# A change to a kernel

A Trainium2 kernel in Tile for eight cores. Each change is traced through the code before it is run; then its result is given, and at the end why.

## The inputs

From the reference program:

~~~python
D_MODEL = 1024
BATCH = 1
SEQ = 256
DEPTH = 1
N_HEADS_ATTN = 8
HEAD_DIM = 64
ATTN_WIDTH = N_HEADS_ATTN * HEAD_DIM
MOBA_BLOCK = 256
MOBA_TOPK = 3
Q_CHUNK = 32
ROPE_THETA = 500000.0
ROT_DIM = HEAD_DIM // 4
CONV_WIDTH = 512
CONV_K = 3
N_BRANCH = 2
IN_COLS = 3 * ATTN_WIDTH + 3 * CONV_WIDTH + N_BRANCH * D_MODEL
N_GROUPS = 4
EXPERTS_PER_GROUP = 8
N_EXPERTS = N_GROUPS * EXPERTS_PER_GROUP
TOPK_IN_GROUP = 2
D_EXPERT = 512
MOE_BLOCK = 128
N_MOD = 6
EPS = 1e-6
kernel_name = "hybrid_moba_shortconv_hmoe_block"
_drawn_inputs = setup_float32
def setup_float32(seed: int = 0) -> dict:
    key = jax.random.key(0)
    ks = jax.random.split(key, 24)
    L, D = DEPTH, D_MODEL
    f32 = jnp.float32
    nrm = lambda k, shape, s: jax.random.normal(k, shape, f32) * s
    return {
        "x": nrm(ks[0], (BATCH, SEQ, D), 1.0),
        "c": nrm(ks[1], (BATCH, D), 1.0),
        "w_ada": nrm(ks[2], (L, D, N_MOD * D), 0.5 * D ** -0.5),
        "b_ada": nrm(ks[3], (L, N_MOD * D), 0.02),
        "g_norm1": 1.0 + nrm(ks[4], (L, D), 0.02),
        "g_norm2": 1.0 + nrm(ks[5], (L, D), 0.02),
        "w_in": nrm(ks[6], (L, D, IN_COLS), D ** -0.5),
        "g_q": 1.0 + nrm(ks[7], (L, HEAD_DIM), 0.02),
        "g_k": 1.0 + nrm(ks[8], (L, HEAD_DIM), 0.02),
        "conv_w": nrm(ks[9], (L, CONV_K, CONV_WIDTH), CONV_K ** -0.5),
        "conv_b": nrm(ks[10], (L, CONV_WIDTH), 0.02),
        "w_pa": nrm(ks[11], (L, ATTN_WIDTH, D), ATTN_WIDTH ** -0.5),
        "w_pb": nrm(ks[12], (L, CONV_WIDTH, D), CONV_WIDTH ** -0.5),
        "w_o": nrm(ks[13], (L, D, D), D ** -0.5),
        "w_rg": nrm(ks[14], (L, D, N_GROUPS), D ** -0.5),
        "b_rg": nrm(ks[15], (L, N_GROUPS), 0.01),
        "w_re": nrm(ks[16], (L, D, N_EXPERTS), D ** -0.5),
        "b_re": nrm(ks[17], (L, N_EXPERTS), 0.01),
        "w1": nrm(ks[18], (L, N_EXPERTS, D, D_EXPERT), D ** -0.5),
        "w3": nrm(ks[19], (L, N_EXPERTS, D, D_EXPERT), D ** -0.5),
        "w2": nrm(ks[20], (L, N_EXPERTS, D_EXPERT, D), D_EXPERT ** -0.5),
    }
def setup_float32(seed=0):
    import zlib
    import numpy as np
    out = dict(_drawn_inputs(seed))
    spreads = {}
    factors = {'g_norm1': 5.427,
     'g_norm2': 27.151,
     'g_q': 64.0,
     'g_k': 64.0,
     'conv_b': 54.474,
     'b_rg': 200.0,
     'b_re': 64.0}
    for name, (base, spread) in spreads.items():
        noise = np.random.default_rng([zlib.crc32(name.encode()), seed]).standard_normal(out[name].shape)
        drawn = base * np.exp(spread * noise) if base else spread * noise
        out[name] = __import__('jax').numpy.asarray(drawn.astype(out[name].dtype))
    for name, factor in factors.items():
        out[name] = (out[name] * factor).astype(out[name].dtype)
    return out
def setup_inputs():
    return {k: jnp.asarray(v).astype(jnp.bfloat16) for k, v in setup_float32(0).items()}
~~~

## The kernel

This version passes the check below. Parts that the changes do not touch are left out, as marked.

~~~python
import numpy as np
import concourse.bass as bass
import concourse.tile as tile
from concourse import mybir
ALL = ("core_a", "core_b", "hbm")
BF = mybir.dt.bfloat16
F16 = mybir.dt.float16
F32 = mybir.dt.float32
AF = mybir.ActivationFunctionType
ALU = mybir.AluOpType
AX = mybir.AxisListType
EPS = 1e-6
CAP = 32
PIECES = ((0, 512), (512, 256), (768, 256))
WIN = 6
ET = mybir.EngineType
ENGINES = (ET.Pool, ET.Activation, ET.PE, ET.DVE, ET.SP)
GROUPS = [list(range(8))]
def input_shard_spec():
    return {
        "w_ada": (None, None, ALL),
        "b_ada": (None, ALL),
# ... lines 23 to 33 left out
def _const_tables():
    p = np.arange(128)
    pos = np.arange(256, dtype=np.float32)
    inv = (np.float32(500000.0) ** (-np.arange(0, 16, 2, dtype=np.float32) / np.float32(16))).astype(np.float32)
    ang = pos[:, None] * inv[None, :]
    cos, sin = np.cos(ang).astype(np.float32), np.sin(ang).astype(np.float32)
    c4 = np.repeat(cos.reshape(2, 128, 1, 8), 2, axis=2).transpose(1, 0, 2, 3).reshape(128, 32)
    s4 = np.repeat(sin.reshape(2, 128, 1, 8), 2, axis=2).transpose(1, 0, 2, 3).reshape(128, 32)
    jcol = (p % 32 + 1).astype(np.float32)[:, None]
    iota = np.broadcast_to(np.arange(1, 33, dtype=np.float32)[None], (128, 32))
    return np.ascontiguousarray(np.concatenate([c4, s4, jcol, iota], axis=1).astype(np.float32))
def kernel(tc, ins, outs):
    nc = tc.nc
# ... lines 47 to 50 left out
    with (tc.sbuf_pool(name="sb", bufs=1) as sb, tc.psum_pool(name="ps", bufs=4) as ps,
          tc.psum_pool(name="ph", bufs=4) as ph):
        def T(shape, dt, name):
            return sb.tile(shape, dt, name=name)
        early = tc.sbuf_pool(name="early", bufs=1)
        early_p = early.__enter__()
        def TE(shape, dt, name):
            return early_p.tile(shape, dt, name=name)
        def P(shape, dt, name):
            return ps.tile(shape, dt, name=name, tag="bank")
        def PH(shape, dt, name):
            return ph.tile(shape, dt, name=name, tag="hold")
        class Ordered:
            def __init__(self, engine):
                self.engine = engine
            def __getattr__(self, name):
                f = getattr(self.engine, name)
                def call(*args, **kwargs):
                    i = f(*args, **kwargs)
                    self.last = tc.keep_in_program_order(i)
                    return i
                return call
        sp = Ordered(nc.sync)
        dma = sp.dma_start
        vec = Ordered(nc.vector)
        act = Ordered(nc.scalar)
        pool = nc.gpsimd
        pe = Ordered(nc.tensor)
        mm = pe.matmul
        tr = pe.transpose
        def after(i, j):
            tc.add_manual_dep(i.ins, j.ins.name,
                              mybir.DependencyInfo(mybir.DependencyClass.Sync, mybir.DependencyReason.DATA),
                              reason="order of loads")
        def pow2(m):
            vec.tensor_scalar(m, m, 1e-30, None, op0=ALU.max)
            vec.tensor_scalar(m.bitcast(mybir.dt.int32), m.bitcast(mybir.dt.int32), 0x7F800000, None, op0=ALU.bitwise_and)
        act.preload_act_table_set("natural_log_exp_and_others")
        rows = T([14, 128], BF, "rows")
        rowsg = T([16, 128], BF, "rowsg")
        xt = TE([128, 2, 1024], BF, "xt")
        wada = TE([128, 8, 768], BF, "wada")
        wada_v = ins["w_ada"][0].rearrange("(k p) c -> p k c", p=128)
        win = TE([128, 8, 640], BF, "win")
        win_v = ins["w_in"][0].rearrange("(k p) c -> p k c", p=128)
        grow = T([1, 128], BF, "grow")
        crow = T([4, 128], BF, "crow")
        con = T([128, table.shape[1]], F32, "con")
        wro = T([128, 36], BF, "wro")
        wr = T([128, 8, 36], BF, "wr")
        def load_win64(j):
            return dma(out=win[:, :, 64 * j:64 * j + 64], in_=win_v[:, :, bass.ds(pid * 64 + 512 * j, 64)])
        def load_wada(i):
            return dma(out=wada[:, 2 * i:2 * i + 2, :], in_=wada_v[:, 2 * i:2 * i + 2, :])
# ... lines 105 to 121 left out
        dma(out=crow[3:4, 64:128], in_=ins["conv_b"][0:1, :])
        identf = T([128, 128], F32, "identf")
        identb = T([128, 128], BF, "identb")
        identh = T([128, 128], F16, "identh")
        idown = T([128, 16], BF, "idown")
        pool.memset(identf[:], 0.0)
        pool.affine_select(out=identf[:], in_=identf[:], compare_op=ALU.not_equal, fill=1.0, base=0,
                           pattern=[[-1, 128]], channel_multiplier=1)
        vec.tensor_copy(identb[:], identf[:])
        vec.tensor_copy(identh[:], identf[:])
        vec.tensor_copy(idown[:], identf[:, bass.ds(pid * 16, 16)])
        trib = T([128, 128], BF, "trib")
        pool.memset(trib[:], 0.0)
        pool.affine_select(out=trib[:], in_=trib[:], compare_op=ALU.is_ge, fill=-1e30, base=0,
                           pattern=[[-1, 128]], channel_multiplier=1)
        UO = T([128, 256], BF, "UO")
        pool.memset(UO[:], 1.0)
        pool.affine_select(out=UO[:, 0:128], in_=UO[:, 0:128], compare_op=ALU.is_ge, fill=0.0, base=0,
                           pattern=[[1, 128]], channel_multiplier=-1)
        onesb = T([128, 128], BF, "onesb")
        pool.memset(onesb[:], 1.0)
        onesf = T([128, 32], F32, "onesf")
        pool.memset(onesf[:], 1.0)
        epsc = T([128, 1], F32, "epsc")
        pool.memset(epsc[:], EPS)
        X = T([32, 32, 32], BF, "X")
        pool.tensor_copy(X[:], identf[0:32, 0:32].unsqueeze(2).to_broadcast([32, 32, 32]))
        u = T([128, 258], F32, "u")
        pool.memset(u[64:128, 0:2], 0.0)
        Wc = T([128, 8, 256], BF, "Wc")
        mod_s = T([128, 6], F32, "mod_s")
        mod = T([128, 8, 6], F32, "mod")
        yas = T([16, 4, 256], BF, "yas")
        yb2 = T([128, 256], F16, "yb2")
        ybs = T([16, 1032], F16, "ybs")
        YAB = T([128, 2, 1032], F16, "YAB")
        YA = YAB[:, 0, 0:1024].bitcast(BF)
        YB = YAB[:, 1]
        PP = T([128, 4, 8, 130], F16, "PP")
        part = [PP[:, i] for i in range(2)]
        PR = [PP[:, 2 + i] for i in range(2)]
        FR = [T([128, 8, 128], F32, "FR%d" % i) for i in range(2)]
        h2t = T([32, 1024], BF, "h2t")
        x1t = T([32, 1024], BF, "x1t")
        cw = T([32, 36], F32, "cw")
        H2 = T([128, 2, 1024], BF, "H2")
        CW = T([128, 2, 36], F32, "CW")
        X1S = T([128, 2, 128], BF, "X1S")
        NP = range(len(PIECES))
        ys = [T([128, w], BF, "ys%d" % n) for n, (_, w) in enumerate(PIECES)]
        YR = [T([128, 8, w // 8], BF, "YR%d" % n) for n, (_, w) in enumerate(PIECES)]
        os_ = [T([128, 2, w // 8], BF, "os%d" % n) for n, (_, w) in enumerate(PIECES)]
        OA = [T([128, 2, 8, w // 8], BF, "OA%d" % n) for n, (_, w) in enumerate(PIECES)]
        L = slice(0, 64)
        H = slice(64, 128)
        with tc.collective(replica_groups=GROUPS,
                           shared_outs=[t[:] for t in (mod, wr, H2, CW, X1S, *FR, *YR, *OA)] + [YA, YB, *PR],
                           sems=16) as cc:
            s_mod, s_w, s_b, s_a, s_p0, s_p1, s_h, s_c, s_x, s_y0, s_y1, s_y2, s_o0, s_o1, s_o2, s_f = cc.sems
            bc = cc.remote_dma_broadcast_einops
            colp = P([128, 14], BF, "colp")
            tr(colp[:], rows[:], identb[0:14, 0:14])
            cols = T([128, 30], F32, "cols")
            vec.tensor_copy(cols[:, 0:14], colp[:])
            th = T([128, 8], F32, "th")
            act.activation(th[:], cols[:, 0:8], AF.Exp, scale=-1.0)
            vec.tensor_scalar(th[:], th[:], 1.0, None, op0=ALU.add)
            vec.reciprocal(th[:], th[:])
            sc = T([128, 8], F16, "sc")
            vec.tensor_mul(sc[:], cols[:, 0:8], th[:])
            ss = T([128, 2], F32, "ss")
            rst = T([128, 2], F32, "rst")
            xn = TE([128, 2, 1024], F16, "xn")
            tp = [PH([128, 4, 256], F16, "tp%d" % g) for g in range(2)]
            for t in range(2):
                act.activation(Wc[:, 0:4, :].rearrange("p a b -> p (a b)"), xt[:, t, :], AF.Square, accum_out=ss[:, t:t + 1])
                act.activation(rst[:, t:t + 1], ss[:, t:t + 1], AF.Ln, scale=1.0 / 1024, bias=epsc[:])
                act.activation(rst[:, t:t + 1], rst[:, t:t + 1], AF.Exp, scale=-0.5)
                vec.tensor_scalar(xn[:, t, :], xt[:, t, :], rst[:, t:t + 1], None, op0=ALU.mult)
            modp = P([128, 6], F32, "modp")
            def modp_mm(k):
                for i in range(6):
                    m = mm(modp[:, i:i + 1], lhsT=wada[:, k, 128 * i:128 * i + 128], rhs=sc[:, k:k + 1],
                           start=(k == 0 and i == 0), stop=(k == 7), skip_group_check=True)
                return m
            def x_tr(t):
                for k in range(8):
                    tr(tp[k // 4][:, k % 4, 128 * t:128 * t + 128], xn[:, t, 128 * k:128 * k + 128], identh[:])
            modp_mm(0)
            modp_mm(1)
# ... lines 212 to 219 left out
            vec.tensor_add(mod_s[:], modp[:], cols[:, 8:14])
            i1 = bc(mod[:], mod_s[:], remote_sem=s_mod, repeat="R p f -> S p R f")
            iw = bc(wr[:], wro[:], remote_sem=s_w, repeat="R p f -> S p R f")
            after(dma(out=con[:], in_=con_d[:]), gate)
            for j in (5, 4):
                load_win64(j)
            for j in (1, 0):
                dma(out=win[:, :, 384 + 128 * j:512 + 128 * j],
                    in_=win_v[:, :, bass.ds(pid * 128 + 3072 + 1024 * j, 128)])
            wpab = T([128, 2, 4, 128], BF, "wpab")
            dma(out=wpab[:, 1], in_=ins["w_pb"][0].rearrange("(q a) c -> q a c", a=4))
            brow = T([1, 36], BF, "brow")
            dma(out=brow[:, 0:4], in_=ins["b_rg"][0:1, :])
# ... lines 233 to 236 left out
            def wload(out_, in_):
                i = dma(out=out_, in_=in_)
                if len(last) >= WIN:
                    after(i, last[-WIN])
                last.append(i)
# ... lines 242 to 262 left out
            grp = P([128, 128], F32, "grp")
            mm(grp[:], lhsT=onesb[0:1, :], rhs=grow[:], start=True, stop=True)
            grb = T([128, 2, 64], F32, "grb")
            act.copy(grb[:], grp[:].rearrange("p (a d) -> p a d", a=2))
            cc.wait_inc(s_mod, i1, acquire=[mod[:]])
            modf = mod[:].rearrange("p r f -> p (r f)")
            A1 = T([128, 8], F32, "A1")
            vec.scalar_tensor_tensor(A1[:], modf[:, 8:16], 1.0, cols[:, 14:22], op0=ALU.add, op1=ALU.mult)
            hT = TE([128, 8, 256], F16, "hT")
            KO = (0, 4, 1, 5, 2, 6, 3, 7)
            for k in KO:
                if k >= 4:
                    act.activation(hT[:, k, :], tp[k // 4][:, k % 4, :], AF.Identity, scale=A1[:, k:k + 1], bias=modf[:, k:k + 1])
                else:
                    vec.tensor_scalar(hT[:, k, :], tp[k // 4][:, k % 4, :], A1[:, k:k + 1], modf[:, k:k + 1],
                                      op0=ALU.mult, op1=ALU.add)
            A2 = T([128, 8], F32, "A2")
            vec.scalar_tensor_tensor(A2[:], modf[:, 32:40], 1.0, cols[:, 22:30], op0=ALU.add, op1=ALU.mult)
            qkvp = P([128, 2, 192], F32, "qkvp")
            for k in KO:
                for t in range(2):
                    mm(qkvp[:, t, :], lhsT=hT[:, k, 128 * t:128 * t + 128], rhs=win[:, k, 0:192],
                       start=(k == 0 and t == 0), stop=(k == 7), skip_group_check=True)
            cvx = PH([128, 2, 256], F32, "cvx")
            cvb = PH([128, 256], F32, "cvb")
            for k in range(8):
                for (a_, j) in ((0, 0), (1, 2)):
                    mm(cvx[H, a_, :], lhsT=win[:, k, 192 + 64 * j:256 + 64 * j], rhs=hT[:, k, :],
                       start=(k == 0 and a_ == 0), stop=(k == 7), skip_group_check=True)
            qk_ps = qkvp[:, :, 0:128].rearrange("p t (a d) -> p t a d", a=2)
            sq = T([128, 2, 2, 64], F32, "sq")
            act.activation(sq[:], qk_ps, AF.Square)
            qg = T([128, 2, 2, 64], F32, "qg")
            vec.tensor_mul(qg[:], qk_ps, grb[:].unsqueeze(1).to_broadcast([128, 2, 2, 64]))
            qss = T([128, 4], F32, "qss")
            vec.tensor_reduce(qss[:], sq[:].rearrange("p t a d -> p (t a) d"), axis=AX.X, op=ALU.add)
            rq = T([128, 2, 2], F32, "rq")
            rqf = rq[:].rearrange("p t a -> p (t a)")
# ... lines 301 to 304 left out
            rb = T([128, 4, 2, 8], F32, "rb")
            c4v = c4.rearrange("p (f d) -> p f d", f=4).unsqueeze(2).to_broadcast([128, 4, 2, 8])
            s4v = s4.rearrange("p (f d) -> p f d", f=4).unsqueeze(2).to_broadcast([128, 4, 2, 8])
            vec.tensor_mul(ra[:], q16, c4v)
            vec.tensor_mul(rb[:], q16, s4v)
            vec.tensor_sub(q16[:, :, 0, :], ra[:, :, 0, :], rb[:, :, 1, :])
            vec.tensor_add(q16[:, :, 1, :], ra[:, :, 1, :], rb[:, :, 0, :])
            kr = T([128, 2, 64], F32, "kr")
            vec.tensor_mul(kr[:], qg[:, :, 1, :], rq[:, :, 1:2].to_broadcast([128, 2, 64]))
            rq8 = T([128, 2], F32, "rq8")
            vec.tensor_scalar(rq8[:], rq[:, :, 0], 0.125, None, op0=ALU.mult)
            xbs = T([128, 256], F32, "xbs")
            act.copy(xbs[H], cvx[H, 0, :])
            ccp = P([128, 4], BF, "ccp")
            tr(ccp[H, :], crow[:, 64:128], identb[0:4, 0:4])
            cc4 = T([128, 4], F32, "cc4")
            vec.tensor_copy(cc4[H], ccp[H])
            qT_p = P([64, 256], F32, "qT_p")
            kT_p = P([64, 256], F32, "kT_p")
            for t in range(2):
                tr(qT_p[:, 128 * t:128 * t + 128], qg[:, t, 0, :], identf[:])
            for t in range(2):
                tr(kT_p[:, 128 * t:128 * t + 128], kr[:, t, :], identf[:])
            qT = T([64, 256], F32, "qT")
            kT = T([64, 256], F32, "kT")
            act.copy(qT[:], qT_p[:])
            vec.tensor_copy(kT[:], kT_p[:])
            scp = P([128, 3, 128], F32, "scp")
            mm(scp[:, 0, :], lhsT=identb[:], rhs=trib[:], start=True, stop=False, skip_group_check=True)
            mm(scp[:, 2, :], lhsT=identb[:], rhs=trib[:], start=False, stop=False, skip_group_check=True)
            mm(scp[:, 0, :], lhsT=qT[:, 0:128], rhs=kT[:, 0:128], start=False, stop=True, skip_group_check=True)
            mm(scp[:, 1:3, :], lhsT=qT[:, 128:256], rhs=kT[:], start=False, stop=True, skip_group_check=True)
            y0 = T([128, 256], F32, "y0")
            yb = T([128, 256], F32, "yb")
            vec.tensor_mul(u[H, 2:258], cvx[H, 1, :], xbs[H])
            vec.tensor_scalar(y0[H], u[H, 2:258], cc4[H, 2:3], cc4[H, 3:4], op0=ALU.mult, op1=ALU.add)
            vec.scalar_tensor_tensor(y0[H], u[H, 1:257], cc4[H, 1:2], y0[H], op0=ALU.mult, op1=ALU.add)
            vec.scalar_tensor_tensor(y0[H], u[H, 0:256], cc4[H, 0:1], y0[H], op0=ALU.mult, op1=ALU.add)
            for k in range(8):
                mm(cvb[H], lhsT=win[:, k, 256:320], rhs=hT[:, k, :], start=(k == 0), stop=(k == 7))
            gtp = PH([128, 2, 256], F32, "gtp")
            for j in (1, 0):
                for k in range(8):
                    mm(gtp[:, j, :], lhsT=win[:, k, 384 + 128 * j:512 + 128 * j], rhs=hT[:, k, :],
                       start=(k == 0 and j == 1), stop=(k == 7), skip_group_check=True)
            early.__exit__(None, None, None)
            late = tc.sbuf_pool(name="late", bufs=1, reuse_waits="tile")
            late_p = late.__enter__()
            W2 = late_p.tile([128, 4, 4, 1024], BF, name="W2")
            for (c0, cw_) in PIECES:
                for f2 in range(2):
                    for e in range(4):
                        v = ins["w2"][0, e].rearrange("(k p) f -> p k f", p=128)
                        for i in range(cw_ // 256):
                            wd = 2 // (cw_ // 256)
                            wload(W2[:, e, 2 * f2 + wd * i:2 * f2 + wd * i + wd, c0:c0 + cw_], v[:, 2 * f2 + wd * i:2 * f2 + wd * i + wd, c0:c0 + cw_])
            vsb = T([128, 2, 64], BF, "vsb")
            act.copy(vsb[:], qkvp[:, :, 128:192])
            nmx = T([128, 2], F32, "nmx")
            vec.tensor_reduce(nmx[:, 0:1], scp[:, 0, :], axis=AX.X, op=ALU.max, negate=True)
            vec.tensor_reduce(nmx[:, 1:2], scp[:, 1:3, :].rearrange("p a k -> p (a k)"), axis=AX.X, op=ALU.max, negate=True)
            vec.tensor_mul(nmx[:], nmx[:], rq8[:])
            pex = T([128, 3, 128], F32, "pex")
            den = T([128, 2], F32, "den")
            pn = T([128, 3, 128], BF, "pn")
            act.activation(pex[:, 0, :], scp[:, 0, :], AF.Exp, scale=rq8[:, 0:1], bias=nmx[:, 0:1], accum_out=den[:, 0:1])
            act.activation(pex[:, 1:3, :], scp[:, 1:3, :], AF.Exp, scale=rq8[:, 1:2], bias=nmx[:, 1:2], accum_out=den[:, 1:2])
            vec.tensor_mul(yb[H], y0[H], cvb[H])
            ysc = T([128, 2], F32, "ysc")
            vec.tensor_reduce(ysc[H, 0:1], yb[H], axis=AX.X, op=ALU.max, apply_absolute_value=True)
            pow2(ysc[H, 0:1])
            vec.reciprocal(ysc[H, 1:2], ysc[H, 0:1])
            vec.tensor_scalar(yb2[H], yb[H], ysc[H, 1:2], None, op0=ALU.mult)
            ysp = P([16, 4], F32, "ysp")
            for a in range(4):
                mm(ysp[:, a:a + 1], lhsT=identf[H, 64 + a:128:4], rhs=ysc[H, 0:1], start=True, stop=True)
            ybp = [P([16, 2, 256], F32, "ybp%d" % i) for i in range(2)]
            for a in range(4):
                mm(ybp[a // 2][:, a % 2, :], lhsT=identh[H, 64 + a:128:4], rhs=yb2[H], start=True, stop=True)
            act.copy(ybs[:, 1024:1032].bitcast(F32), ysp[:])
            for i in range(2):
                act.copy(ybs[:, 512 * i:512 * i + 512], ybp[i][:].rearrange("p a t -> p (a t)"))
            ib = bc(YB, ybs[:], remote_sem=s_b, repeat="R p f -> S (R p) f")
            vec.reciprocal(den[:], den[:])
            vec.tensor_scalar(pn[:, 0, :], pex[:, 0, :], den[:, 0:1], None, op0=ALU.mult)
            vec.tensor_scalar(pn[:, 1:3, :], pex[:, 1:3, :], den[:, 1:2], None, op0=ALU.mult)
            pT_p = P([128, 3, 128], BF, "pT_p")
            for b in range(3):
                tr(pT_p[:, b, :], pn[:, b, :], identb[:])
            pT = T([128, 3, 128], BF, "pT")
            vec.tensor_copy(pT[:], pT_p[:])
            for i in range(2):
                yap = P([16, 2, 256], F32, "yap")
                for a in (2 * i, 2 * i + 1):
                    v0, v1 = (vsb[:, t, a:64:4] for t in range(2))
                    mm(yap[:, a % 2, 0:128], lhsT=v0, rhs=pT[:, 0, :], start=True, stop=True)
                    mm(yap[:, a % 2, 128:256], lhsT=v0, rhs=pT[:, 1, :], start=True, stop=False)
                    mm(yap[:, a % 2, 128:256], lhsT=v1, rhs=pT[:, 2, :], start=False, stop=True)
                (act.copy if i == 0 else vec.tensor_copy)(yas[:, 2 * i:2 * i + 2, :], yap[:])
            ia = bc(YA, yas[:].rearrange("p a t -> p (a t)"), remote_sem=s_a, repeat="R p f -> S (R p) f")
            gt = T([128, 2, 256], F32, "gt")
            for j in (1, 0):
# ... lines 407 to 411 left out
            vec.tensor_copy(wrf[:], wr[:])
            browf = T([1, 36], F32, "browf")
            vec.tensor_copy(browf[:], brow[:])
            shb = T([128, 8, 32], F32, "shb")
            vec.tensor_copy(shb[:], modf[:, 24:32].unsqueeze(2).to_broadcast([128, 8, 32]))
            lbp = P([32, 36], F32, "lbp")
            for k in range(8):
                mm(lbp[:], lhsT=shb[:, k, :], rhs=wrf[:, k, :], start=(k == 0), stop=False)
            mm(lbp[:], lhsT=onesf[0:1, :], rhs=browf[:], start=False, stop=True)
            lb = T([32, 36], F32, "lb")
            act.copy(lb[:], lbp[:])
            cc.wait_inc(s_b, ib, acquire=[YB])
            wpbs = T([128, 4, 128], BF, "wpbs")
            vec.tensor_mul(wpbs[:], wpab[:, 1], YB[:, 1024:1032].bitcast(F32).unsqueeze(2).to_broadcast([128, 4, 128]))
            pb = P([128, 256], F32, "pb")
            for a in range(4):
                mm(pb[:], lhsT=wpbs[:, a, :], rhs=YB[:, 256 * a:256 * a + 256], start=(a == 0), stop=(a == 3))
            mb = T([128, 256], F32, "mb")
            mbh = T([128, 256], BF, "mbh")
            mbl = T([128, 256], BF, "mbl")
            ma = T([128, 256], BF, "ma")
            vec.tensor_mul(mb[:], gt[:, 1, :], pb[:])
            vec.tensor_copy(mbh[:], mb[:])
            vec.tensor_sub(mbl[:], mb[:], mbh[:])
            cc.wait_inc(s_a, ia, acquire=[YA])
            pa = P([128, 256], F32, "pa")
            for a in range(4):
                mm(pa[:], lhsT=wpab[:, 0, a, :], rhs=YA[:, 256 * a:256 * a + 256], start=(a == 0), stop=(a == 3))
            vec.tensor_mul(ma[:], gt[:, 0, :], pa[:])
            ip = []
            ga1 = modf[:, 16:24]
            gs = T([128, 8], F32, "gs")
            for g in range(2):
                pps = []
                for k in range(4 * g, 4 * g + 4):
                    if k % 2 == 0:
                        pp = PH([128, 2, 256], F32, "pp")
                        pps.append(pp)
                    for (i, m_) in enumerate((mbh, mbl)):
                        mm(pp[:, k % 2, :], lhsT=wo[:, k, :], rhs=m_[:], start=(k % 2 == 0 and i == 0), stop=False,
                           skip_group_check=True)
                    if k % 2 == 1:
                        for k_ in (k - 1, k):
                            mm(pp[:, k_ % 2, :], lhsT=wo[:, k_, :], rhs=ma[:], start=False, stop=True, skip_group_check=True)
                K = slice(4 * g, 4 * g + 4)
                pm = T([128, 4], F32, "pm%d" % g)
                psc = T([128, 2], F32, "psc%d" % g)
                for i in range(2):
                    vec.tensor_reduce(pm[:, 2 * i:2 * i + 2], pps[i][:], axis=AX.X, op=ALU.max, apply_absolute_value=True)
                vec.tensor_mul(pm[:], pm[:], ga1[:, K])
                vec.tensor_reduce(psc[:, 0:1], pm[:], axis=AX.X, op=ALU.max, apply_absolute_value=True)
                pow2(psc[:, 0:1])
                vec.reciprocal(psc[:, 1:2], psc[:, 0:1])
                vec.tensor_scalar(gs[:, K], ga1[:, K], psc[:, 1:2], None, op0=ALU.mult)
                pool.tensor_copy(part[g][:, :, 128:130].bitcast(F32), psc[:, 0:1].unsqueeze(2).to_broadcast([128, 8, 1]))
                for k4 in range(4):
                    k = 4 * g + k4
                    dst_ = part[g][:, :, 32 * k4:32 * k4 + 32].rearrange("p s (h i) -> p s h i", h=2)
                    src_ = pps[k4 // 2][:, k4 % 2, :].rearrange("p (h s i) -> p s h i", h=2, s=8)
                    if k4 < 2:
                        act.activation(dst_, src_, AF.Copy, scale=gs[:, k:k + 1])
                    else:
                        vec.tensor_scalar(dst_, src_, gs[:, k:k + 1], None, op0=ALU.mult)
                ip.append(bc(PR[g], part[g], remote_sem=(s_p0, s_p1)[g], rearrange="R p S f -> S p R f"))
            wra = T([128, 8, 36], F32, "wra")
            vec.tensor_mul(wra[:], wrf[:], A2[:].unsqueeze(2).to_broadcast([128, 8, 36]))
            g2T_p = P([8, 128], F32, "g2T_p")
            tr(g2T_p[:], modf[:, 40:48], identf[:])
            g2T = T([8, 128], F32, "g2T")
            act.copy(g2T[:], g2T_p[:])
            g2r = T([128, 1024], F32, "g2r")
            for g in range(2):
                g2p = P([128, 512], F32, "g2p")
                for k4 in range(4):
                    mm(g2p[:, 128 * k4:128 * k4 + 128], lhsT=identf[0:8, 4 * g + k4:4 * g + k4 + 1].to_broadcast([8, 128]), rhs=g2T[:], start=True, stop=True)
                act.copy(g2r[:, 512 * g:512 * g + 512], g2p[:])
            x1 = T([128, 8, 32], F32, "x1")
            ub = T([128, 8, 32], BF, "ub")
            sq2 = T([128, 8, 32], F32, "sq2")
            s2p = P([32, 1], F32, "s2p")
            lgp = P([32, 36], F32, "lgp")
            h2p = PH([32, 1024], BF, "h2p")
            x1p = PH([32, 1024], BF, "x1p")
            x1b = T([128, 8, 32], BF, "x1b")
            for g in range(2):
                cc.wait_inc((s_p0, s_p1)[g], ip[g], acquire=[PR[g]])
                K = slice(4 * g, 4 * g + 4)
                xk = x1[:, K].rearrange("p k t -> p (k t)")
                for r in range(8):
                    vec.scalar_tensor_tensor(xk, PR[g][:, r, 0:128], PR[g][:, r, 128:130].bitcast(F32),
                                             xk if r else xoT[:, K].rearrange("p k t -> p (k t)"), op0=ALU.mult, op1=ALU.add)
                act.activation(sq2[:, K], x1[:, K], AF.Square)
                vec.tensor_mul(ub[:, K], x1[:, K], A2[:, K].unsqueeze(2).to_broadcast([128, 4, 32]))
                for k in range(4 * g, 4 * g + 4):
                    mm(lgp[:], lhsT=x1[:, k, :], rhs=wra[:, k, :], start=(k == 0), stop=(k == 7))
                for k in range(4 * g, 4 * g + 4):
                    mm(s2p[:], lhsT=sq2[:, k, :], rhs=onesf[:, 0:1], start=(k == 0), stop=(k == 7))
                for k in range(4 * g, 4 * g + 4):
                    tr(h2p[:, 128 * k:128 * k + 128], ub[:, k, :], identb[:])
            rs2 = cw[:, 35:36]
            act.activation(rs2, s2p[:], AF.Ln, scale=1.0 / 1024, bias=epsc[0:32, :])
            act.activation(rs2, rs2, AF.Exp, scale=-0.5)
            lg = T([32, 36], F32, "lg")
            vec.scalar_tensor_tensor(lg[:], lgp[:], rs2, lb[:], op0=ALU.mult, op1=ALU.add)
            act.copy(h2t[:], h2p[:])
            ngm = T([32, 1], F32, "ngm")
            gm = T([32, 1], F32, "gm")
            vec.tensor_reduce(gm[:], lg[:, 0:4], axis=AX.X, op=ALU.max)
            vec.tensor_scalar(ngm[:], gm[:], -1.0, None, op0=ALU.mult)
            gmask = T([32, 4], F32, "gmask")
            vec.tensor_scalar(gmask[:], lg[:, 0:4], gm[:], -1e30, op0=ALU.is_lt, op1=ALU.mult)
            gex = T([32, 4], F32, "gex")
            act.activation(gex[:], lg[:, 0:4], AF.Exp, bias=ngm[:], accum_out=cw[:, 34:35])
            vec.tensor_add(cw[:, 0:32].rearrange("p (g e) -> p g e", g=4), lg[:, 4:36].rearrange("p (g e) -> p g e", g=4),
                           gmask[:].unsqueeze(2).to_broadcast([32, 4, 8]))
            top = T([32, 8], F32, "top")
            vec.max(out=top[:], in_=cw[:, 0:32])
            vec.tensor_copy(cw[:, 32:34], top[:, 0:2])
            ih = ic = ix = 0
            hq = [slice(16 * h, 16 * h + 16) for h in range(2)]
            for h in range(2):
                ic += bc(CW[:, h, :], cw[hq[h], :], remote_sem=s_c, repeat="R p f -> S (R p) f")
            for h in range(2):
                ih += bc(H2[:, h, :], h2t[hq[h], :], remote_sem=s_h, repeat="R p f -> S (R p) f")
            act.copy(x1b[:], x1[:])
            for k in range(8):
                tr(x1p[:, 128 * k:128 * k + 128], x1b[:, k, :], identb[:])
            x1v = x1t[:].rearrange("p (s d) -> p s d", s=8)
            act.copy(x1v[:, :, 0:64], x1p[:, 0:512].rearrange("p (s d) -> p s d", s=8))
            act.copy(x1v[:, :, 64:128].rearrange("p s (a d) -> p s a d", a=2),
                     x1p[:, 512:1024].rearrange("p (a s d) -> p s a d", a=2, s=8))
            for h in range(2):
                ix += bc(X1S[:, h, :], x1t[hq[h], :], remote_sem=s_x, rearrange="R p (S d) -> S (R p) d")
            cc.wait_inc(s_c, ic, acquire=[CW[:]])
            mask = T([128, 2, 32], BF, "mask")
            vec.tensor_tensor(mask[:], CW[:, :, 0:32], CW[:, :, 33:34].to_broadcast([128, 2, 32]), op=ALU.is_ge)
            posp = P([128, 2, 32], F32, "posp")
            mm(posp[:], lhsT=UO[:, 0:128], rhs=mask[:], start=True, stop=False, skip_group_check=True)
            mm(posp[:, 1, :], lhsT=UO[:, 128:256], rhs=mask[:, 0, :], start=False, stop=True, skip_group_check=True)
            pTp = P([32, 256], F32, "pTp")
            mm(pTp[:], lhsT=mask[:, 0, :], rhs=UO[:], start=True, stop=False, skip_group_check=True)
            mm(pTp[:, 128:256], lhsT=mask[:, 1, :], rhs=UO[:, 0:128], start=False, stop=True, skip_group_check=True)
            mTp = P([32, 256], BF, "mTp")
            for h in range(2):
                tr(mTp[:, 128 * h:128 * h + 128], mask[:, h, :], identb[:])
            cnp = P([1, 32], F32, "cnp")
            for h in range(2):
# ... lines 559 to 561 left out
            cnt = T([1, 1], mybir.dt.int32, "cnt")
            vec.tensor_reduce(cnt[:], cnp[:], axis=AX.X, op=ALU.max)
            sel = T([128, 8, 32], F16, "sel")
            for h in range(2):
                vec.tensor_tensor(sel[:, 4 * h:4 * h + 4, :], iota32.unsqueeze(1).to_broadcast([128, 4, 32]),
                                  posm[:, h, bass.ds(pid * 4, 4)].unsqueeze(2).to_broadcast([128, 4, 32]),
                                  op=ALU.is_equal)
            selr = T([128, 2, 128], F16, "selr")
            selv = sel[:].rearrange("p (h e) j -> p h (e j)", h=2)
            for h in range(2):
                vec.tensor_scalar(selr[:, h, :], selv[:, h, :], CW[:, h, 35:36], None, op0=ALU.mult)
            ex = T([128, 2, 32], F32, "ex")
            vec.tensor_tensor(ex[:], CW[:, :, 0:32], CW[:, :, 32:33].to_broadcast([128, 2, 32]), op=ALU.subtract)
# ... lines 575 to 591 left out
            for i in loads:
                if i.ins.engine in before:
                    tc.add_manual_dep(i.ins, before[i.ins.engine].ins.name,
# ... lines 595 to 629 left out
            sl = late_p.tile([128, 512], F32, name="sl")
# ... lines 631 to 634 left out
            for f2 in range(2):
                F = slice(256 * f2, 256 * f2 + 256)
# ... lines 637 to 648 left out
            def down(n):
                c0, w = PIECES[n]
                yp = PH([128, w], F32, "yp%d" % n)
                for f in range(4):
                    for e in range(4):
                        mm(yp[32 * e:32 * e + 32, :], lhsT=hidT[:, f, 32 * e:32 * e + 32],
                           rhs=W2[:, e, f, c0:c0 + w], start=(f == 0), stop=(f == 3))
                vec.tensor_mul(ys[n][:], yp[:], g2r[:, c0:c0 + w])
                iy[n] = bc(YR[n][:], ys[n][:].rearrange("p (s d) -> p s d", s=8), remote_sem=s_y[n],
                           rearrange="R p S f -> S p R f")
# ... lines 659 to 672 left out
            with tc.If(over > CAP):
# ... lines 674 to 676 left out
                HT = YAB[:].rearrange("p a b -> p (a b)")[:, 0:2048].bitcast(BF).rearrange("p (k t) -> p k t", k=8)
# ... lines 678 to 730 left out
~~~

## The check

Each version is built for the chip and then run in the instruction-level simulator with its race detector on. The run must end, and the outputs must be finite and agree with the reference within bounds. A version can fail by a data race, a semaphore race, a deadlock, NaN or inf, wrong values, a read of memory that it has not written, or a refusal by the build. The simulator fills memory that was never written with NaN and refuses most reads of bytes that still belong to an earlier tile. Tile gives a tile its slot at its first write; tiles of one tag take their slots in the order in which the code first writes them, while other ready work may be reordered; a deadlock over slots is found when the kernel is built.

## Change 1, to the kernel above

~~~diff
--- before.py
+++ after.py
@@ -83,7 +83,6 @@
                               mybir.DependencyInfo(mybir.DependencyClass.Sync, mybir.DependencyReason.DATA),
                               reason="order of loads")
         def pow2(m):
-            vec.tensor_scalar(m, m, 1e-30, None, op0=ALU.max)
             vec.tensor_scalar(m.bitcast(mybir.dt.int32), m.bitcast(mybir.dt.int32), 0x7F800000, None, op0=ALU.bitwise_and)
         act.preload_act_table_set("natural_log_exp_and_others")
         rows = T([14, 128], BF, "rows")
@@ -149,15 +148,17 @@
         u = T([128, 258], F32, "u")
         pool.memset(u[64:128, 0:2], 0.0)
         Wc = T([128, 8, 256], BF, "Wc")
+        st = T([128, 6], F32, "st")
+        pool.memset(st[:], 0.0)
         mod_s = T([128, 6], F32, "mod_s")
         mod = T([128, 8, 6], F32, "mod")
         yas = T([16, 4, 256], BF, "yas")
         yb2 = T([128, 256], F16, "yb2")
-        ybs = T([16, 1032], F16, "ybs")
-        YAB = T([128, 2, 1032], F16, "YAB")
+        ybs = T([16, 1044], F16, "ybs")
+        YAB = T([128, 2, 1044], F16, "YAB")
         YA = YAB[:, 0, 0:1024].bitcast(BF)
         YB = YAB[:, 1]
-        PP = T([128, 4, 8, 130], F16, "PP")
+        PP = T([128, 4, 8, 128], F16, "PP")
         part = [PP[:, i] for i in range(2)]
         PR = [PP[:, 2 + i] for i in range(2)]
         FR = [T([128, 8, 128], F32, "FR%d" % i) for i in range(2)]
@@ -329,6 +330,10 @@
             kT = T([64, 256], F32, "kT")
             act.copy(qT[:], qT_p[:])
             vec.tensor_copy(kT[:], kT_p[:])
+            scratch = Wc[:].rearrange("p a b -> p (a b)")
+            for (i, w_) in ((1, wpab[:, 1]), (0, wpab[:, 0]), (2, wo[:])):
+                w_ = w_.rearrange("p k c -> p (k c)")
+                act.activation(scratch[:, 0:w_.shape[1]], w_, AF.Square, accum_out=st[:, i:i + 1])
             scp = P([128, 3, 128], F32, "scp")
             mm(scp[:, 0, :], lhsT=identb[:], rhs=trib[:], start=True, stop=False, skip_group_check=True)
             mm(scp[:, 2, :], lhsT=identb[:], rhs=trib[:], start=False, stop=False, skip_group_check=True)
@@ -360,6 +365,8 @@
                             wload(W2[:, e, 2 * f2 + wd * i:2 * f2 + wd * i + wd, c0:c0 + cw_], v[:, 2 * f2 + wd * i:2 * f2 + wd * i + wd, c0:c0 + cw_])
             vsb = T([128, 2, 64], BF, "vsb")
             act.copy(vsb[:], qkvp[:, :, 128:192])
+            vec.tensor_reduce(st[:, 3:4], vsb[:].rearrange("p t d -> p (t d)"), axis=AX.X, op=ALU.max, apply_absolute_value=True)
+            vec.tensor_reduce(st[:, 5:6], modf[:, 16:24], axis=AX.X, op=ALU.max, apply_absolute_value=True)
             nmx = T([128, 2], F32, "nmx")
             vec.tensor_reduce(nmx[:, 0:1], scp[:, 0, :], axis=AX.X, op=ALU.max, negate=True)
             vec.tensor_reduce(nmx[:, 1:2], scp[:, 1:3, :].rearrange("p a k -> p (a k)"), axis=AX.X, op=ALU.max, negate=True)
@@ -371,17 +378,23 @@
             act.activation(pex[:, 1:3, :], scp[:, 1:3, :], AF.Exp, scale=rq8[:, 1:2], bias=nmx[:, 1:2], accum_out=den[:, 1:2])
             vec.tensor_mul(yb[H], y0[H], cvb[H])
             ysc = T([128, 2], F32, "ysc")
-            vec.tensor_reduce(ysc[H, 0:1], yb[H], axis=AX.X, op=ALU.max, apply_absolute_value=True)
+            vec.tensor_reduce(st[H, 4:5], yb[H], axis=AX.X, op=ALU.max, apply_absolute_value=True)
+            vec.tensor_scalar(ysc[H, 0:1], st[H, 4:5], 1e-30, None, op0=ALU.max)
             pow2(ysc[H, 0:1])
             vec.reciprocal(ysc[H, 1:2], ysc[H, 0:1])
             vec.tensor_scalar(yb2[H], yb[H], ysc[H, 1:2], None, op0=ALU.mult)
-            ysp = P([16, 4], F32, "ysp")
+            stp = P([6, 128], F32, "stp")
+            tr(stp[:], st[:], identf[:])
+            smx = T([6, 1], F32, "smx")
+            vec.tensor_reduce(smx[:], stp[:], axis=AX.X, op=ALU.max)
+            ysp = P([16, 10], F32, "ysp")
             for a in range(4):
                 mm(ysp[:, a:a + 1], lhsT=identf[H, 64 + a:128:4], rhs=ysc[H, 0:1], start=True, stop=True)
             ybp = [P([16, 2, 256], F32, "ybp%d" % i) for i in range(2)]
             for a in range(4):
                 mm(ybp[a // 2][:, a % 2, :], lhsT=identh[H, 64 + a:128:4], rhs=yb2[H], start=True, stop=True)
-            act.copy(ybs[:, 1024:1032].bitcast(F32), ysp[:])
+            mm(ysp[:, 4:10], lhsT=smx[:].to_broadcast([6, 16]), rhs=identf[0:6, 0:6], start=True, stop=True)
+            act.copy(ybs[:, 1024:1044].bitcast(F32), ysp[:])
             for i in range(2):
                 act.copy(ybs[:, 512 * i:512 * i + 512], ybp[i][:].rearrange("p a t -> p (a t)"))
             ib = bc(YB, ybs[:], remote_sem=s_b, repeat="R p f -> S (R p) f")
@@ -421,8 +434,28 @@
             lb = T([32, 36], F32, "lb")
             act.copy(lb[:], lbp[:])
             cc.wait_inc(s_b, ib, acquire=[YB])
+            gst = YB[:, 1024:1044].bitcast(F32)
+            gsp = P([6, 128], F32, "gsp")
+            tr(gsp[:], gst[:, 4:10], identf[:])
+            gmx = T([6, 1], F32, "gmx")
+            vec.tensor_reduce(gmx[:], gsp[:], axis=AX.X, op=ALU.max)
+            gmp = P([128, 6], F32, "gmp")
+            mm(gmp[:], lhsT=gmx[:].to_broadcast([6, 128]), rhs=identf[0:6, 0:6], start=True, stop=True)
             wpbs = T([128, 4, 128], BF, "wpbs")
-            vec.tensor_mul(wpbs[:], wpab[:, 1], YB[:, 1024:1032].bitcast(F32).unsqueeze(2).to_broadcast([128, 4, 128]))
+            vec.tensor_mul(wpbs[:], wpab[:, 1], gst[:, 0:4].unsqueeze(2).to_broadcast([128, 4, 128]))
+            gmb = T([128, 6], F32, "gmb")
+            vec.tensor_scalar(gmb[:, 0:3], gmp[:, 0:3], 0.5, None, op0=ALU.pow)
+            vec.tensor_copy(gmb[:, 3:6], gmp[:, 3:6])
+            bnd = T([128, 4], F32, "bnd")
+            vec.tensor_mul(bnd[:, 0:2], gmb[:, 0:2], gmb[:, 3:5])
+            vec.tensor_tensor(bnd[:, 2:3], bnd[:, 0:1], bnd[:, 1:2], op=ALU.add)
+            vec.tensor_scalar(bnd[:, 2:3], bnd[:, 2:3], gmb[:, 2:3], gmb[:, 5:6], op0=ALU.mult, op1=ALU.mult)
+            vec.tensor_scalar(bnd[:, 2:3], bnd[:, 2:3], 128.0 * 256.0, 1e-30, op0=ALU.mult, op1=ALU.max)
+            pow2(bnd[:, 2:3])
+            vec.reciprocal(bnd[:, 3:4], bnd[:, 2:3])
+            gs = T([128, 8], F32, "gs")
+            vec.tensor_scalar(gs[:], modf[:, 16:24], bnd[:, 3:4], 16384.0, op0=ALU.mult, op1=ALU.mult)
+            vec.tensor_scalar(bnd[:, 2:3], bnd[:, 2:3], 1.0 / 16384, None, op0=ALU.mult)
             pb = P([128, 256], F32, "pb")
             for a in range(4):
                 mm(pb[:], lhsT=wpbs[:, a, :], rhs=YB[:, 256 * a:256 * a + 256], start=(a == 0), stop=(a == 3))
@@ -439,40 +472,25 @@
                 mm(pa[:], lhsT=wpab[:, 0, a, :], rhs=YA[:, 256 * a:256 * a + 256], start=(a == 0), stop=(a == 3))
             vec.tensor_mul(ma[:], gt[:, 0, :], pa[:])
             ip = []
-            ga1 = modf[:, 16:24]
-            gs = T([128, 8], F32, "gs")
-            for g in range(2):
-                pps = []
-                for k in range(4 * g, 4 * g + 4):
-                    if k % 2 == 0:
-                        pp = PH([128, 2, 256], F32, "pp")
-                        pps.append(pp)
+            for g in range(4):
+                pp = PH([128, 2, 256], F32, "pp")
+                for k2 in range(2):
                     for (i, m_) in enumerate((mbh, mbl)):
-                        mm(pp[:, k % 2, :], lhsT=wo[:, k, :], rhs=m_[:], start=(k % 2 == 0 and i == 0), stop=False,
+                        mm(pp[:, k2, :], lhsT=wo[:, 2 * g + k2, :], rhs=m_[:], start=(k2 == 0 and i == 0), stop=False,
                            skip_group_check=True)
-                    if k % 2 == 1:
-                        for k_ in (k - 1, k):
-                            mm(pp[:, k_ % 2, :], lhsT=wo[:, k_, :], rhs=ma[:], start=False, stop=True, skip_group_check=True)
-                K = slice(4 * g, 4 * g + 4)
-                pm = T([128, 4], F32, "pm%d" % g)
-                psc = T([128, 2], F32, "psc%d" % g)
-                for i in range(2):
-                    vec.tensor_reduce(pm[:, 2 * i:2 * i + 2], pps[i][:], axis=AX.X, op=ALU.max, apply_absolute_value=True)
-                vec.tensor_mul(pm[:], pm[:], ga1[:, K])
-                vec.tensor_reduce(psc[:, 0:1], pm[:], axis=AX.X, op=ALU.max, apply_absolute_value=True)
-                pow2(psc[:, 0:1])
-                vec.reciprocal(psc[:, 1:2], psc[:, 0:1])
-                vec.tensor_scalar(gs[:, K], ga1[:, K], psc[:, 1:2], None, op0=ALU.mult)
-                pool.tensor_copy(part[g][:, :, 128:130].bitcast(F32), psc[:, 0:1].unsqueeze(2).to_broadcast([128, 8, 1]))
-                for k4 in range(4):
-                    k = 4 * g + k4
-                    dst_ = part[g][:, :, 32 * k4:32 * k4 + 32].rearrange("p s (h i) -> p s h i", h=2)
-                    src_ = pps[k4 // 2][:, k4 % 2, :].rearrange("p (h s i) -> p s h i", h=2, s=8)
-                    if k4 < 2:
+                for k2 in range(2):
+                    mm(pp[:, k2, :], lhsT=wo[:, 2 * g + k2, :], rhs=ma[:], start=False, stop=True, skip_group_check=True)
+                for k2 in range(2):
+                    k = 2 * g + k2
+                    k4 = k % 4
+                    dst_ = part[k // 4][:, :, 32 * k4:32 * k4 + 32].rearrange("p s (h i) -> p s h i", h=2)
+                    src_ = pp[:, k2, :].rearrange("p (h s i) -> p s h i", h=2, s=8)
+                    if g % 2 == 1:
                         act.activation(dst_, src_, AF.Copy, scale=gs[:, k:k + 1])
                     else:
                         vec.tensor_scalar(dst_, src_, gs[:, k:k + 1], None, op0=ALU.mult)
-                ip.append(bc(PR[g], part[g], remote_sem=(s_p0, s_p1)[g], rearrange="R p S f -> S p R f"))
+                if g % 2 == 1:
+                    ip.append(bc(PR[g // 2], part[g // 2], remote_sem=(s_p0, s_p1)[g // 2], rearrange="R p S f -> S p R f"))
             wra = T([128, 8, 36], F32, "wra")
             vec.tensor_mul(wra[:], wrf[:], A2[:].unsqueeze(2).to_broadcast([128, 8, 36]))
             g2T_p = P([8, 128], F32, "g2T_p")
@@ -496,10 +514,14 @@
             for g in range(2):
                 cc.wait_inc((s_p0, s_p1)[g], ip[g], acquire=[PR[g]])
                 K = slice(4 * g, 4 * g + 4)
-                xk = x1[:, K].rearrange("p k t -> p (k t)")
-                for r in range(8):
-                    vec.scalar_tensor_tensor(xk, PR[g][:, r, 0:128], PR[g][:, r, 128:130].bitcast(F32),
-                                             xk if r else xoT[:, K].rearrange("p k t -> p (k t)"), op0=ALU.mult, op1=ALU.add)
+                r4 = T([128, 4, 128], F32, "r4_%d" % g)
+                vec.tensor_add(r4[:], PR[g][:, 0:4], PR[g][:, 4:8])
+                r2 = T([128, 2, 128], F32, "r2_%d" % g)
+                vec.tensor_add(r2[:], r4[:, 0:2], r4[:, 2:4])
+                r1 = T([128, 128], F32, "r1_%d" % g)
+                vec.tensor_add(r1[:], r2[:, 0], r2[:, 1])
+                vec.scalar_tensor_tensor(x1[:, K].rearrange("p k t -> p (k t)"), r1[:], bnd[:, 2:3],
+                                         xoT[:, K].rearrange("p k t -> p (k t)"), op0=ALU.mult, op1=ALU.add)
                 act.activation(sq2[:, K], x1[:, K], AF.Square)
                 vec.tensor_mul(ub[:, K], x1[:, K], A2[:, K].unsqueeze(2).to_broadcast([128, 4, 32]))
                 for k in range(4 * g, 4 * g + 4):
~~~

### Trace

1. The hunks, in order.
 - `pow2` loses its floor of 1e-30.
 - New `st` [128,6] F32 is zeroed by Pool. `ybs` and `YAB` rows grow from 1032 to 1044, and `PP` rows shrink from 130 to 128.
 - Three ScalarE Squares accumulate weight sums into `st[:, 0:3]`, with `Wc` as scratch.
 - Two Vector reductions fill `st[:, 3:4]` and `st[:, 5:6]`.
 - `st[H, 4:5]` gets the maximum of `yb`. `stp` (tag "bank") transposes `st`, `smx` reduces it, and `ysp` widens to [16,10] with a fifth matmul.
 - After the wait on `s_b`: `gsp`, `gmx`, `gmp`, `gmb`, `bnd`, and `gs` from one global bound.
 - The projection loop runs over four `pp` tiles instead of two groups of two; the scale columns and the Pool copy go.
 - The receive side becomes a tree of adds, `r4`, `r2`, `r1`, and one fused multiply-add with `bnd[:, 2:3]`.

2. `pow2` without its floor. Printed calls: `ysc[H, 0:1]`, which now follows `vec.tensor_scalar(ysc[H, 0:1], st[H, 4:5], 1e-30, None, op0=ALU.max)`, and `bnd[:, 2:3]`, which follows a multiply with `op1=ALU.max` and 1e-30. Neither reciprocal can meet a zero. Whether a left-out line calls `pow2` is not visible.

3. Layout. A `YAB` row is 2088 bytes, so `YB` starts at byte 2088 and its F32 tail at 2088+2048 = 4136; both divide by 4. The tail of 20 F16 is 10 F32, matching `ysp` [16,10]. `YA` keeps its 1024 elements. `HT` takes the first 2048 of 2088 flattened elements, in bounds. `part[g]` and `PR[g]` are both [128,8,128]; no printed line still reads columns 128:130.

4. Who writes `st` before `tr(stp[:], st[:], identf[:])`? Columns 0 to 2 come from `accum_out=st[:, i:i + 1]` for i = 1, 0, 2; 3 and 5 from reductions over all partitions; 4 on the upper half from `yb`, the lower half from the memset. No byte is unwritten. `scratch` is 2048 wide; the widest input, `wo` as [128,8,128], needs 1024. The accumulators are F32. The loads of `wo` and `wpab[:, 0]` are left out. The Square reads tiles, so Tile orders it behind their DMAs.

5. Slots of tag "bank", four. The sequence is qkvp, ccp, qT_p, kT_p, scp, stp, ysp, ybp0, ybp1. `scp` takes the slot of `ccp`, freed by `vec.tensor_copy(cc4[H], ccp[H])`; `stp` takes one freed by the `qT` or `kT` copy; `ysp` takes the other. `qkvp` ends at the `vsb` copy and `scp` at the second Exp, both earlier in code than `ybp`. After the wait, `gsp` and `gmp` come behind `lbp`, which ends at `act.copy(lb[:], lbp[:])`; each has a reader before `pb`'s consumer. No cycle. The "hold" tag still sees four `pp` tiles in the same place.

6. Engine order. Vector's `smx` waits on PE's `stp`; PE reaches that after the `gtp` matmuls, needing Vector work placed before `smx` and the ScalarE Squares. PE's `gmp` waits on `gmx`, which Vector issues before `wpbs`. Neither waits on something placed behind it. The removed blocks carried no explicit wait: `cc.wait_inc((s_p0, s_p1)[g], ip[g], acquire=[PR[g]])` stays, and each broadcast occurs once per pair, at g = 1 and g = 3, so `ip` still has two entries.

7. Does the fifth `ysp` matmul collide in its bank? The first four take K from partitions 64 to 127; `mm(ysp[:, 4:10], lhsT=smx[:].to_broadcast([6, 16]), ...)` takes K = 6 at partition 0. These are different row tiles writing one bank and quadrant; for different row tiles of one tiling mode the Trainium skill's PSUM page says software must keep such writes apart, as they may overlap in time. Between them in PE order stand four `ybp` matmuls of 256 columns on rows 64 to 127, the row tile that `ysp` uses. Matmuls start and complete in program order by the skill's TensorE page, so the fifth starts no earlier than the fourth `ybp` matmul, which itself must stream behind three others on its rows. Those three cover far more cycles than the roughly 128 of a drain. An overlap with `ysp[:, 3:4]` is thus not expected, though no semaphore states it; this remains a risk. The `start=True` flag clears bits only, and no `ysp` column accumulates.

8. Values of the broadcast. Out[p, j] = sum over k of smx[k]·I[k, j] = smx[j], on 16 rows per core. After `YB` arrives, its 128 rows hold all eight cores' six maxima; `gsp` and `gmx` reduce across them, and `gmp` spreads them to 128 partitions. Every core computes from the same data, so one power of two serves sender and receiver. `acquire=[YB]` covers the tail.

9. Operands. `gmb[:, 0:3]` takes a square root by `ALU.pow` on one PSUM input; the Trainium skill does not say whether pow exists. The two pointer scalars `gmb[:, 2:3]` and `gmb[:, 5:6]` are both F32. The tree's first add reads F16 SBUF, and all three write F32. `gs` multiplies by the reciprocal before `bnd[:, 2:3]` is divided by 16384, in Vector order; the reciprocal column is not rewritten.

10. Overflow of F16? |pb| is at most 128 partitions times sqrt(4) times row norm times maximum, so 256; the outer product adds 128, giving `128.0 * 256.0`. With gates at most 1 (their line is left out) the quotient stays below 2 after the power-of-two floor, so below 32768 after 16384, under 65504.

11. Underflow? With `g_norm1` near 5.4, h is near 5.6, so `yb` has an rms near 175 and a maximum of perhaps 5000. With norms near 1.1 and a ga1 maximum near 1.1, the bound is near 2e8 and its floor 1.3e8, making one scaled unit 8192. A partial near 9 becomes 1.1e-3, a normal F16 (normals start at 6.1e-5). Values below lose at most about 3e-8·8192 = 2.4e-4, small beside x1 of order 1 to 26. Routing should not move beyond what F16 partials already allowed.

12. The tree: `r4` = 0:4 + 4:8, `r2` = 0:2 + 2:4, `r1` = both, all eight cores once. Then x1 = r1·(bound/16384) + xoT. The F32 tiles add about 7 KiB per partition; the total cannot be formed.

13. Weighing: no certain fault. The riskiest accesses are the fifth `ysp` matmul in another row tile, which step 7 leaves a risk, and the loose F16 bound, closed by step 11's magnitudes. Space and `ALU.pow` are lesser doubts. The forecast is that the version should pass.

Verdict before the run: it passes the check (chance of passing: 73 in 100).

### Result

The version produced NaN or inf.

~~~text
concourse.bass_interp.WorkerFailure: Worker process crashed during simulation: 1 (exit code 1)
Worker 1 raised bass_rust.NonfiniteError: ybs_180 has 16 nan elements, 0.09578544061302681%
~~~

## Trying a fix

The message names `ybs` on worker 1: 16 of its 16·1044 = 16704 F16 elements, one per row, read as NaN. `act.copy(ybs[:, 1024:1044].bitcast(F32), ysp[:])` stores F32 words there, and the check reads halves. Before, all were powers of two with a zero low half. The fifth `ysp` matmul adds six maxima with full mantissas; a low half with bits 10 to 14 set and a nonzero remainder is an F16 NaN. A true NaN in `smx` would have stopped the run at the fifth matmul, which reads `smx`. So one finite maximum, repeated on 16 rows, fits. The repair can clear the low halves, without materially lowering the bound. Rounding `smx` through BF16 does so before the broadcast, which also protects `YAB`; a mask by `pow2` could halve each factor.

~~~diff
--- before.py
+++ after.py
@@ -388,4 +388,7 @@
             smx = T([6, 1], F32, "smx")
             vec.tensor_reduce(smx[:], stp[:], axis=AX.X, op=ALU.max)
+            smb = T([6, 1], BF, "smb")
+            vec.tensor_copy(smb[:], smx[:])
+            vec.tensor_copy(smx[:], smb[:])
             ysp = P([16, 10], F32, "ysp")
             for a in range(4):
~~~

A BF16 value held in F32 has a zero low half, and its high half looks like an F16 NaN only from exponent field 248 upward, far above these maxima. Rounding lowers the bound by under one percent, so scaled partials stay near 32768 at most, below 65504. The added tile is tiny. Later code has not run yet: `ALU.pow` and the effect of the coarser common scale on routing remain the risks. Chance of passing: 77 in 100.

The patched version stopped with an error in the simulator.

~~~text
concourse.bass_interp.WorkerFailure: Worker process crashed during simulation: 1 (exit code 1), 3 (exit code 1), 4 (exit code 1), 5 (exit code 1), 7 (exit code 1)
Worker 1 raised NotImplementedError: DVE TensorScalarPtr wait:S[PE_88]>=184 out=[dt.float32@gmb_666_set:[[6, 128], [1, 3]]] in=[dt.float32@gmp_662_set:[[6, 128], [1, 3]], 0.5] op0=AluOpType.pow reverse0=False op1=AluOpType.bypass reverse1=False apply_transpose=False is_tensor_scalar_addr=False is_scalar_tensor_tensor=False is_tensor_tensor_scan=False negate_second_output=False  layer=timed_kernel: pow has no VectorE implementation on trn2 (neuron-cc rejects it); use GpSimd
(The other workers' errors are in this exception's `raised`, and on stderr.)
~~~

### A second try, on top of the first

The first fault is gone: worker 1 passes the `ybs` write and stops later, at an instruction that the NaN had hidden. The message shows a `TensorScalarPtr` on DVE that reads `gmp_662_set` from [6,128] by [1,3] and writes `gmb_666_set` with `op0=AluOpType.pow`; VectorE has no pow on trn2. That is `vec.tensor_scalar(gmb[:, 0:3], gmp[:, 0:3], 0.5, None, op0=ALU.pow)`, which step 9 left open. Workers 3, 4, 5 and 7 stop too; their messages are not shown. The repair has to supply the square root of three sums of squares. GpSimd, which the message suggests, cannot read `gmp` in PSUM. ScalarE can, and the preloaded set holds Ln and Exp, so Exp of half the Ln serves. No other printed line uses pow.

~~~diff
--- before.py
+++ after.py
@@ -448,5 +448,6 @@
             vec.tensor_mul(wpbs[:], wpab[:, 1], gst[:, 0:4].unsqueeze(2).to_broadcast([128, 4, 128]))
             gmb = T([128, 6], F32, "gmb")
-            vec.tensor_scalar(gmb[:, 0:3], gmp[:, 0:3], 0.5, None, op0=ALU.pow)
+            act.activation(gmb[:, 0:3], gmp[:, 0:3], AF.Ln)
+            act.activation(gmb[:, 0:3], gmb[:, 0:3], AF.Exp, scale=0.5)
             vec.tensor_copy(gmb[:, 3:6], gmp[:, 3:6])
             bnd = T([128, 4], F32, "bnd")
~~~

The kernel already takes `rst` and `rs2` by Ln and Exp. The three sums are positive, so Ln is finite, and the small error of the tables lies far inside the F16 margin. All cores apply the same functions to the same maxima, so their powers of two agree. ScalarE waits only for PE's `gmp`, which needs nothing queued behind it. Left over are routing under the coarser common scale and later lines that have not run. Chance of passing: 78 in 100.

The patched version passed the check.

The run confirms that both stops are gone; no chip ran it. The Ln and Exp lines cure the missing pow. The BF16 round trip only quieted the check: `gst` reads F32 words that were finite before it. It costs two Vector copies and a little of the bound's margin. Against "could halve each factor": for the three sums the square root limits that loss to √2. A separate F32 tile for the statistics would also serve.

## Why change 1 failed

The first message follows from this rule: finiteness is judged as operands are read (most reads, not all), in the dtype of the view that reads them, whatever view wrote them; the broadcast reads `ybs[:]` with no bitcast, so as F16. In the kernel before the change, `pow2(ysc[H, 0:1])` left only powers of two in that tail: low half-word zero, high half-word not all ones in its exponent below 2^121.

The second fault's rule comes from the second message: VectorE has no pow on trn2, so a square root has to come from another engine or other functions. No printed line of the kernel before the change uses pow.

On a chip these are plain bytes, sent by DMA and read back as F32, so only the checker objects (not run).

The trace in hindsight. Step 3 is true as far as it goes but stopped short: "The tail of 20 F16 is 10 F32, matching `ysp` [16,10]" tests size and alignment, and step 8 tests the F32 values. Neither asked what the half-words look like in a tile declared `T([16, 1044], F16, "ybs")`.

The printed code showed the difference: every F32 value that the printed lines of the earlier kernel put into an F16 tile by a bitcast, `ysc` and `psc`, had passed through `pow2`, while `smx` goes in unfloored. If the bits are spread evenly, 1 half-word in 32 has the all-ones exponent. The maximum of `vsb` is a BF value, whose low half-word in F32 is zero, so not all of the "six maxima with full mantissas" of the first try have one. The maximum of `modf[:, 16:24]` is the same on every core. The other four maxima on eight cores, with that one, give 33 low half-words, so a hit was more likely than not, at about 65 in 100. Step 2 dealt with `pow2` only as a guard against zero and missed this second effect.

Step 9 raised `ALU.pow` on Vector, and step 13 then ranked it a lesser doubt. It was a sure stop, hidden behind the first.

Step 7's worry about the fifth `ysp` matmul was not reported. The patched version keeps that matmul in the same place, and its behaviour on a chip is not run.

To carry over. When F32 values are bitcast into an F16 tile that is later read through an F16 view, check the bit pattern of each half-word: powers of two of ordinary size are safe there, arbitrary F32 values are not. Check too that the chosen engine implements each ALU operation that a change brings in.
